# A change to a kernel

A Trainium2 kernel in raw Bass. Each change is traced through the code before it is run; then its result is given, and at the end why.

## The inputs

From the reference program:

~~~python
D_MODEL = 1024
BATCH = 1
SEQ = 256
DEPTH = 2
HEAD_DIM = 64
N_HEADS = D_MODEL // HEAD_DIM
H_FOX = N_HEADS // 2
H_NSA = N_HEADS - H_FOX
NSA_GROUPS = 2
H_MOBA = N_HEADS
D_FF = -(-(8 * D_MODEL) // (3 * 256)) * 256
ROPE_THETA = 10000.0
RMS_EPS = 1e-6
Q_BLOCK = 128
CMP_STRIDE = 16
CMP_LEN = 2 * CMP_STRIDE
CMP_HIDDEN = 4 * HEAD_DIM
SLC_BLOCK = 64
SLC_TOPN = 16
WINDOW = 512
MOBA_BLOCK = 256
MOBA_TOPK = 3
MOBA_Q_CHUNK = 32
NEG_INF = -1e30
EVEN_SPLITS = (3 * [H_FOX * HEAD_DIM] + [H_FOX] + [H_NSA * HEAD_DIM]
               + 6 * [NSA_GROUPS * HEAD_DIM] + [3 * H_NSA])
EVEN_IN = sum(EVEN_SPLITS)
EVEN_SPLIT_IDX = [int(c) for c in np.cumsum(EVEN_SPLITS)[:-1]]
DEPTH_2 = 1
HGRN_HEADS = 8
HGRN_DK = 128
HGRN_DV = D_MODEL // HGRN_HEADS
HGRN_KEY_WIDTH = HGRN_HEADS * HGRN_DK
HGRN_WIDTH = HGRN_HEADS * HGRN_DV
HGRN_CHUNK = 64
HYENA_WIDTH = D_MODEL
HYENA_SHORT = 3
HYENA_BANDS = 16
HYENA_EMB = 1 + 2 * HYENA_BANDS
HYENA_FILTER_HIDDEN = 64
def setup_inputs(seed=0):
    out = dict(first_inputs(seed))
    for name, value in second_inputs(seed + 1).items():
        if name != "x":
            out[name + "_2"] = value
    return out
def setup_inputs(seed=0):
    import zlib
    import numpy as np
    out = dict(_drawn_inputs(seed))
    spreads = {}
    factors = {'norm_mix_g_2': 8.0,
     'hgrn_lb_logits_2': 8.0,
     'hgrn_norm_g_2': 42.004,
     'hyena_conv_b_2': 28.657,
     'filt_w1_2': 3.328,
     'filt_b1_2': 8.0,
     'filt_freq1_2': 8.0,
     'filt_w2_2': 3.061,
     'filt_b2_2': 8.0,
     'filt_freq2_2': 8.0,
     'filt_w3_2': 3.058,
     'filt_decay_2': 8.0,
     'norm_ffn_g_2': 63.8,
     'norm_final_g_2': 22.893}
    for name, (base, spread) in spreads.items():
        noise = np.random.default_rng([zlib.crc32(name.encode()), seed]).standard_normal(out[name].shape)
        drawn = base * np.exp(spread * noise) if base else spread * noise
        out[name] = __import__('jax').numpy.asarray(drawn.astype(out[name].dtype))
    for name, factor in factors.items():
        out[name] = (out[name] * factor).astype(out[name].dtype)
    return out
~~~

## The kernel

This version passes the check below. Parts that the changes do not touch are left out, as marked.

~~~python
from contextlib import ExitStack
import numpy as np
import concourse.bass as bass
from concourse import mybir
ALU = mybir.AluOpType
ACT = mybir.ActivationFunctionType
F32 = mybir.dt.float32
F32R = mybir.dt.float32r
BF16 = mybir.dt.bfloat16
I32 = mybir.dt.int32
U32 = mybir.dt.uint32
AX_X = mybir.AxisListType.X
P = 128
D = 1024
KC = D // P
T = 256
TT = T // P
HD = 64
# ... lines 19 to 25 left out
NC = T // 16 - 1
# ... lines 27 to 37 left out
for _name, _n in (("fox", N_FOX), ("nsa", N_NSA), ("out0", N_OUT), ("ffn0", N_FFN), ("moba", N_MOBA),
# ... lines 39 to 52 left out
for _name, _n in (("wfg", KC * 40), ("w2k", 2 * HD), ("w2v", 2 * HD), ("pek", 16), ("pev", 16), ("bf", 1),
# ... lines 54 to 67 left out
class Own:
    def __init__(self, eng, sem, i=None, per=0, base=0):
        self.eng, self.sem, self.n, self.i, self.per, self.base = eng, sem, base, i, per, base
    def __call__(self, ins):
        self.n += 1
        ins.then_inc(self.sem, 1)
# ... lines 74 to 76 left out
def build(nc, weights, small, tables, masks, w3, decay, subkeys, gain_row, x, out):
    ctx = ExitStack()
    sems = {}
    def S(stage, what):
        name = f"{stage}_{what}"
        if name not in sems:
            sems[name] = ctx.enter_context(nc.semaphore(name))
        return sems[name]
# ... lines 85 to 102 left out
    ps = ctx.enter_context(nc.psum_tensor("ps", [P, 8, 512], F32))
# ... lines 104 to 119 left out
    hT = carve(KC, T)
# ... lines 121 to 125 left out
    def small_(name, p=P):
        a, n = SMALL[name]
        return sm[0:p, a:a + n]
# ... lines 129 to 139 left out
    YB = ps[:, 4:8, :].rearrange("p a (b t) -> p (a b) t", t=T)
    landed = [S("ring", f"landed{s}") for s in range(RING)]
    ring_used = S("ring", "used")
# ... lines 143 to 162 left out
        for tt in range(TT):
# ... lines 164 to 182 left out
        which, before = RESTS[stream]
        pe.wait_ge(S("split", which), i * per + (before + k + 1))
        return split_index(stream, k) % RING
    def split_project(pe, dst, stream, k, i=0, per=6, pre=None):
        n = slab_split(pe, stream, k, i, per)
        for c in range(KC):
            if pre is not None and c % 2 == 0:
                wait_h_split(pe, pre, c // 2 + 1)
            for t, (a, b) in enumerate(TERMS):
# ... lines 192 to 196 left out
    def split_project_rows(pe, dst, stream, k, i=0, per=6):
        n = slab_split(pe, stream, k, i, per)
        for tt in range(TT):
            for c in range(KC):
                for t, (a, b) in enumerate(TERMS):
# ... lines 202 to 210 left out
    def lead_h_scalar(act, st):
        for c in range(0, KC, 2):
            wait_h(act, st, c + 2)
            act.activation(hsplit[:, 0, c:c + 2, :], hT[:, c:c + 2, :], ACT.Copy).then_inc(S("split", "h_lead"), 1)
    def rest_h_vector(v, st, c):
        v.wait_ge(S("split", "h_lead"), HSPLITS.index(st) * 4 + c // 2 + 1)
        v.tensor_tensor(hsplit[:, 1, c:c + 2, :], hT[:, c:c + 2, :], hsplit[:, 0, c:c + 2, :],
                        ALU.subtract).then_inc(S("split", "h_rest"), 1)
    def wait_h_split(pe, st, steps=4):
# ... lines 220 to 224 left out
    def nth(st, kind=""):
# ... lines 226 to 228 left out
    def wait_h(eng, st, k=KC):
        eng.wait_ge(S("norm", "h"), KC * nth(st, "n") + k)
    def norm_scalar(act, st, src, ready, base, each, bank=7, leads=None, leads_at=3):
# ... lines 232 to 240 left out
    def norm_tensor(pe, st, bank=7):
# ... lines 242 to 246 left out
    def pre_norm_vector(v, st, g):
# ... lines 248 to 250 left out
        for c in range(KC):
            v.scalar_tensor_tensor(hT[:, c, :], xT[:, c, :], gain(g, c), rinv, ALU.mult,
# ... lines 253 to 255 left out
        if st in HSPLITS:
            rest_h_vector(v, st, KC - 2)
    def post_norm_vector(v, st, g, rests=None):
# ... lines 259 to 271 left out
    def split_columns(pe, stream, k, q, bank, i=0, per=6, pre=None):
# ... lines 273 to 275 left out
        for cc in range(2):
            c = 2 * q + cc
            for tt in range(TT):
                for t, (a, b) in enumerate(TERMS_BY_ROW):
# ... lines 280 to 285 left out
    def split_rows_output(pe, stream, k, slot, i=0, per=6, last=False):
        n = slab_split(pe, stream, k, i, per)
        for tt in range(TT):
            for t, (a, b) in enumerate(TERMS_BY_ROW):
# ... lines 290 to 375 left out
        bank = gate_bank(j)
# ... lines 377 to 412 left out
    def rows_norm_scalar(act, st, leads=None):
        steps = S("rows", "scalar")
        for tt in range(TT):
# ... lines 416 to 428 left out
        for c in range(KC):
            if c % 4 == 0:
                pe.wait_ge(S("rows", "scalar"), rows_at(st, 5, 4 + c // 4))
                pe.wait_ge(S("rows", "vector"), rows_at(st, 3, 2 + c // 4))
            for tt in range(TT):
                mm = pe.transpose(YB[:, c, tt * P:(tt + 1) * P], y_rows[:, tt, c * P:(c + 1) * P], eye)
            if c % 2:
                mm.then_inc(S("rows", "tensor"), 1)
    def rows_norm_vector(v, st, g):
        steps = S("rows", "vector")
        v.wait_ge(S("rows", "scalar"), rows_at(st, 5, 3))
        v.reciprocal(row_stats[:, 2, :], row_stats[:, 1, :]).then_inc(steps, 1)
        v.wait_ge(steps, rows_at(st, 3, 1))
        for half in range(2):
            c_ = slice(half * 512, (half + 1) * 512)
            v.tensor_scalar(y_rows[:, 1, c_], YR[:, 1, c_], row_stats[:, 2, 1:2], None, ALU.mult).then_inc(steps, 1)
        for c in range(KC):
            if c % 2 == 0:
                v.wait_ge(S("rows", "tensor"), rows_at(st, TT + KC // 2, TT + c // 2 + 1))
            ins = v.scalar_tensor_tensor(xT[:, c, :], YB[:, c, :], gain(g, c), xT[:, c, :], ALU.mult, ALU.add)
            if c % 2:
                ins.then_inc(S("norm", "x"), 1)
    SEGS = ((1, 0, T), (0, T, P))
    pos[0] = era
    attnT = carve(KC, T)
    y_rows = attnT.rearrange("p (t a) n -> p t (a n)", t=TT)
    qk_raw, qk_turn, qk_tmp = carve(2, T), carve(2, T), carve(2, T)
    vrows = carve(TT, P)
    sc_sb, pr = carve(2, 2, 384), carve(2, 2, 384)
    prT = carve(2, 2, 384)
    top, ntop, total, scale_ = carve(8), carve(8), carve(8), carve(8)
    logit, labs, lexp, lln, lf, csum = (carve(T) for _ in range(6))
    gates = carve(TT, 24)
    shared = pos[0]
    bias_q, bias_k = carve(8, T), carve(8, T)
    pos[0] = shared
    nraw, nrope = carve(4, 2 * T), carve(4, 2 * T)
    vcomp_raw = carve(2, T)
    nv = carve(4, P)
    Xk, Xv = carve(16, 2, NC), carve(16, 2, NC)
    hid, hidT = carve(2, T), carve(4, 32)
    kcT, vcmp = carve(16), carve(HD)
    cs, cp = carve(4, 16), carve(TT, 2, 32)
    ctop, csumc, cscale = carve(4), carve(4), carve(4)
    pcT = carve(T)
    att_end = pos[0]
    causal = table("causal").unsqueeze(1).to_broadcast([P, 2, 384])
    cos2 = table("cos").rearrange("p (a t) -> p a t", a=2)
    sin2 = table("sin").rearrange("p (a t) -> p a t", a=2)
    def scores_tensor(pe, q, k, bank0, bias=None):
        for hh in range(2):
            h_ = slice(HD * hh, HD * hh + HD)
            for tt, c0, keys in SEGS:
                dst = ps[:, bank0 + hh, c0:c0 + keys]
                mm = pe.matmul(dst, q[h_, tt * P:(tt + 1) * P], k[h_, 0:keys], start=True, stop=bias is None)
                if bias is not None:
                    head = bias * 2 + hh
                    mm = pe.matmul(dst, bias_q[0:16, head, tt * P:(tt + 1) * P], bias_k[0:16, head, 0:keys],
                                   start=False, stop=True)
        return mm
    def turn_probs_tensor(pe, br, bank0):
        for hh in range(2):
            for c_out, c_in in ((0, T), (P, 0), (T, P)):
                mm = pe.transpose(ps[:, bank0 + hh, c_out:c_out + P], pr[:, br, hh, c_in:c_in + P], eye)
        return mm
    def values_tensor(pe, br, v0, v1, first, last):
        for hh in range(2):
            h_ = slice(HD * hh, HD * hh + HD)
            pe.matmul(ps[h_, 7, 0:T], v0[:, h_], prT[:, br, hh, 0:T], start=first, stop=False)
            mm = pe.matmul(ps[h_, 7, P:T], v1[:, h_], prT[:, br, hh, T:T + P], start=False, stop=last)
        return mm
    BEFORE = {"fox": 0, "moba": 4}
    def pair_tensor(pe, st, s0, i, u, last, rope):
        n = i * 2 + u
        m = i * 2 + (u + BEFORE[st])
        if rope:
            pe.wait_ge(S("pair", "qk_sb"), m + 1)
            pe.matmul(ps[:, 2, :], table("rot"), qk_raw[:, :, :].rearrange("p a t -> p (a t)"), start=True,
                      stop=True).then_inc(S(st, "turned"), 1)
        project_rows(pe, ps[:, 1, 0:T].rearrange("p (a c) -> p a c", a=TT), s0 + 3 * u + 2, hT, i,
# ... lines 509 to 515 stand in the diff
        pe.wait_ge(S("pair", "probs"), m + 1)
        turn_probs_tensor(pe, 0, 5).then_inc(S("pair", "probsT"), 1)
        pe.wait_ge(S("pair", "v_sb"), m + 1)
        pe.wait_ge(S("pair", "probsT_sb"), m + 1)
        values_tensor(pe, 0, vrows[:, 0, :], vrows[:, 1, :], True, True).then_inc(S("pair", "o"), 1)
    def query_key_tensor(pe, st, s, i):
        project(pe, ps[:, 0, 0:T], s, hT, i, 6)
        project(pe, ps[:, 0, T:2 * T], s + 1, hT, i, 6).then_inc(S("pair", "qk"), 1)
    def query_key_scalar(act, st, n, rope):
        m = n + BEFORE[st]
        act.wait_ge(S("pair", "qk"), m + 1)
        if rope:
            act.activation(qk_raw[:, :, :].rearrange("p a t -> p (a t)"), ps[:, 0, :], ACT.Copy).then_inc(S("pair", "qk_sb"), 1)
        else:
            act.activation(qk_turn[:, 0, :], ps[:, 0, 0:T], ACT.Copy, scale=HD ** -0.5)
            act.activation(qk_turn[:, 1, :], ps[:, 0, T:2 * T], ACT.Copy).then_inc(S("pair", "qk_sb"), 1)
    def exps_scalar(act, br):
        for hh in range(2):
            for g, (tt, c0, keys) in enumerate(SEGS):
                m = (br * 2 + hh) * 2 + g
                ins = act.activation(pr[:, br, hh, c0:c0 + keys], sc_sb[:, br, hh, c0:c0 + keys], ACT.Exp,
                                     bias=ntop[:, m:m + 1], accum_out=total[:, m:m + 1])
        return ins
    def pair_scalar(act, st, i, u, last, rope, chunk0):
        n = i * 2 + u
        m = i * 2 + (u + BEFORE[st])
        act.wait_ge(S("pair", "v"), m + 1)
        act.activation(vrows[:, :, :].rearrange("p a c -> p (a c)"), ps[:, 1, 0:T], ACT.Copy).then_inc(S("pair", "v_sb"), 1)
        act.wait_ge(S("pair", "tops"), m + 1)
        exps_scalar(act, 0).then_inc(S("pair", "exps"), 1)
        if not last:
            query_key_scalar(act, st, n + 1, rope)
        act.wait_ge(S("pair", "o"), m + 1)
        act.activation(attnT[:, bass.ds(n + chunk0, 1), :].rearrange("p a t -> p (a t)"), ps[:, 7, 0:T],
                       ACT.Copy).then_inc(S("pair", "o_sb"), 1)
    def tops_vector(v, own, br, bank0):
        own(v.tensor_tensor(sc_sb[:, br, :, :], ps[:, bank0:bank0 + 2, 0:384], causal, ALU.add))
        m = 4 * br
        for g, (tt, c0, keys) in enumerate(SEGS):
            ins = v.tensor_reduce(top[:, m + g:m + 4:2], sc_sb[:, br, :, c0:c0 + keys], AX_X, ALU.max)
            own(ins)
        return v.tensor_scalar(ntop[:, m:m + 4], top[:, m:m + 4], -1.0, None, ALU.mult)
    def scale_probs_vector(v, br):
        for hh in range(2):
            for g, (tt, c0, keys) in enumerate(SEGS):
                m = (br * 2 + hh) * 2 + g
                p_ = pr[:, br, hh, c0:c0 + keys]
                ins = v.tensor_scalar(p_, p_, scale_[:, m:m + 1], None, ALU.mult)
        return ins
    def pair_vector(v, st, own, i, u, rope):
        n = i * 2 + u
        m = i * 2 + (u + BEFORE[st])
        if rope:
            v.wait_ge(S(st, "turned"), n + 1)
            own(v.tensor_tensor(qk_turn[:, :, :], qk_raw[:, :, :], cos2, ALU.mult))
            own(v.tensor_tensor(qk_tmp[:, :, :], ps[:, 2, :].rearrange("p (a t) -> p a t", a=2), sin2, ALU.mult))
            v.tensor_tensor(qk_turn[:, :, :], qk_turn[:, :, :], qk_tmp[:, :, :], ALU.add).then_inc(S(st, "qk_turn"), 1)
        v.wait_ge(S("pair", "scores"), m + 1)
        tops_vector(v, own, 0, 3).then_inc(S("pair", "tops"), 1)
        v.wait_ge(S("pair", "exps"), m + 1)
        own(v.reciprocal(scale_[:, 0:4], total[:, 0:4]))
        scale_probs_vector(v, 0).then_inc(S("pair", "probs"), 1)
        v.wait_ge(S("pair", "probsT"), m + 1)
        v.tensor_copy(prT[:, 0, :, :], ps[:, 5:7, 0:384]).then_inc(S("pair", "probsT_sb"), 1)
    def fox_tensor(pe, st, pre, s0):
        pe.wait_ge(S("load", "small"), 16)
# ... lines 582 to 600 stand in the diff
        act.wait_ge(S(st, "bias_steps"), 1)
        act.activation(lln[0:16, :], lexp[0:16, :], ACT.Ln).then_inc(S(st, "forget_steps"), 1)
        query_key_scalar(act, st, 0, False)
# ... lines 604 to 609 stand in the diff
        own(v.tensor_scalar(logit[0:16, :], logit[0:16, :], 0.0, None, ALU.min))
        v.wait_ge(S(st, "forget_steps"), 4)
        own(v.tensor_tensor(lf[0:16, :], logit[0:16, :], lln[0:16, :], ALU.subtract))
        own(v.memset(labs[0:16, :], 1.0))
        own(v.tensor_tensor_scan(csum[0:16, :], labs[0:16, :], lf[0:16, :], 0.0, ALU.mult, ALU.add))
        for h in range(8):
            v.tensor_scalar(bias_q[0:16, h, :], csum[0:16, :], table("cmask", 16)[:, 0:1], table("ebot", 16)[:, h:h + 1],
# ... lines 617 to 623 stand in the diff
    def moba_tensor(pe, st, pre, s0):
        wait_h(pe, pre)
        query_key_tensor(pe, st, s0, 0)
        with pe.Fori(0, 3) as i:
            for u in range(2):
                pair_tensor(pe, st, s0, i, u, False, True)
        for u in range(2):
            pair_tensor(pe, st, s0, 3, u, u == 1, True)
    def moba_scalar(act, st):
        query_key_scalar(act, st, 0, True)
        with act.Fori(0, 3) as i:
            for u in range(2):
                pair_scalar(act, st, i, u, False, True, 0)
        for u in range(2):
            pair_scalar(act, st, 3, u, u == 1, True, 0)
    def moba_vector(v, st):
        def turn(i):
            own = Own(v, S(st, "own"), i, 12)
            for u in range(2):
                pair_vector(v, st, own, i, u, True)
            own.end()
        with v.Fori(0, 3) as i:
            turn(i)
        turn(3)
    RAW = (0, "v", 1, 2, 3)
    def nsa_tensor(pe, st, s0):
        def two(bank, s, row):
            project(pe, ps[:, bank, 0:T], s, hT)
            project(pe, ps[:, bank, T:2 * T], s + 1, hT).then_inc(S(st, "raw"), 1)
        def turn(row, bank):
            pe.wait_ge(S(st, "raw_sb"), RAW.index(row) + 1)
            pe.matmul(ps[:, bank, :], table("rot"), nraw[:, row, :], start=True, stop=True).then_inc(S(st, "turned"), 1)
# ... lines 656 to 661 stand in the diff
        project_rows(pe, ps[:, 3, T:2 * T].rearrange("p (a c) -> p a c", a=TT), s0 + 7, hT).then_inc(S(st, "nv"), 1)
        turn(1, 7)
        two(4, s0 + 8, 2)
        pe.wait_ge(S(st, "rope"), 2)
        two(5, s0 + 10, 3)
        turn(2, 6)
        turn(3, 7)
        for kv, X in ((0, Xk), (1, Xv)):
            pe.wait_ge(S(st, "X"), kv + 1)
            for j in range(16):
                s = s0 + 12 + 4 * kv + j // 4
                if j % 4 == 0:
                    slab_here(pe, s)
                w = slab(s)[:, (j % 4) * T:(j % 4 + 1) * T]
                mm = pe.matmul(ps[0:2 * NC, kv, 0:T], X[:, j, :, :].rearrange("p g c -> p (g c)"), w,
                               start=(j == 0), stop=(j == 15))
                if j % 4 == 0:
                    mm.then_inc(ring_used, 1)
            mm.then_inc(S(st, "hidden"), 1)
        for kv in range(2):
            pe.wait_ge(S(st, "gelu"), kv + 1)
            for kt in range(2):
                c = (kv * 2 + kt) * 32
                mm = pe.transpose(ps[:, 2, c:c + 2 * NC], hid[0:2 * NC, kv, kt * P:(kt + 1) * P], eye[0:2 * NC, 0:2 * NC])
        mm.then_inc(S(st, "hiddenT"), 1)
        pe.wait_ge(S(st, "hiddenT_sb"), 1)
        for g in range(2):
            for kt in range(2):
                pe.matmul(ps[HD * g:HD * g + HD, 3, 0:NC], small_("w2k")[:, kt * HD:(kt + 1) * HD],
                          hidT[:, kt, g * NC:(g + 1) * NC], start=(kt == 0), stop=(kt == 1))
        for g in range(2):
            for kt in range(2):
                mm = pe.matmul(ps[32 * g:32 * g + NC, 3, HD:2 * HD], hidT[:, 2 + kt, g * NC:(g + 1) * NC],
                               small_("w2v")[:, kt * HD:(kt + 1) * HD], start=(kt == 0), stop=(kt == 1))
        mm.then_inc(S(st, "comp"), 1)
        pe.wait_ge(S(st, "comp_sb"), 1)
        pe.wait_ge(S(st, "rope"), 4)
        for j in range(4):
            q = nrope[:, 2 + j // 2, (j % 2) * T:(j % 2 + 1) * T]
            for hh in range(2):
                h_ = slice(HD * hh, HD * hh + HD)
                for g, tt in enumerate((1, 0)):
                    mm = pe.matmul(ps[:, hh, 16 * g:16 * g + NC], q[h_, tt * P:(tt + 1) * P], kcT[h_, 0:NC], start=True, stop=True)
            mm.then_inc(S(st, "cscores"), 1)
            scores_tensor(pe, q, nrope[:, 1, 0:T], 3).then_inc(S(st, "scores"), 1)
            scores_tensor(pe, q, nrope[:, 1, T:2 * T], 5).then_inc(S(st, "scores"), 1)
            pe.wait_ge(S(st, "cprobs"), j + 1)
            for g, tt in enumerate((1, 0)):
                mm = pe.transpose(ps[0:HD, 0, T + tt * P:T + (tt + 1) * P], cp[:, g, :, :].rearrange("p h c -> p (h c)"), eye)
            mm.then_inc(S(st, "cprobsT"), 1)
            for br in range(2):
                pe.wait_ge(S(st, "probs"), 2 * j + br + 1)
                turn_probs_tensor(pe, br, 1 + 2 * br).then_inc(S(st, "probsT"), 1)
            for br in range(2):
                pe.wait_ge(S(st, "probsT_sb"), 2 * j + br + 1)
                if br == 0 and j > 0:
                    pe.wait_ge(S(st, "o_sb"), j)
                values_tensor(pe, br, nv[:, 2 * br, :], nv[:, 2 * br + 1, :], br == 0, False)
            pe.wait_ge(S(st, "cprobsT_sb"), j + 1)
            for hh in range(2):
                mm = pe.matmul(ps[HD * hh:HD * hh + HD, 7, 0:T], vcmp[32 * hh:32 * hh + NC, :],
                               pcT[32 * hh:32 * hh + NC, :], start=False, stop=True)
            mm.then_inc(S(st, "o"), 1)
    def nsa_scalar(act, st):
        def take(row, bank, dst):
            act.wait_ge(S(st, "raw"), RAW.index(row) + 1)
            act.activation(dst, ps[:, bank, :], ACT.Copy).then_inc(S(st, "raw_sb"), 1)
        take(0, 0, nraw[:, 0, :])
        take("v", 1, vcomp_raw[:, :, :].rearrange("p a t -> p (a t)"))
        take(1, 2, nraw[:, 1, :])
        act.wait_ge(S(st, "nv"), 1)
        act.activation(nv[:, :, :].rearrange("p a c -> p (a c)"), ps[:, 3, :], ACT.Copy)
        take(2, 4, nraw[:, 2, :])
        take(3, 5, nraw[:, 3, :])
        for kv in range(2):
            act.wait_ge(S(st, "hidden"), kv + 1)
            act.activation(hid[0:2 * NC, kv, :], ps[0:2 * NC, kv, 0:T], ACT.Gelu_apprx_tanh).then_inc(S(st, "gelu"), 1)
        act.wait_ge(S(st, "comp"), 1)
        act.activation(kcT[:, 0:NC], ps[:, 3, 0:NC], ACT.Copy)
        act.activation(vcmp[0:NC, :], ps[0:NC, 3, HD:2 * HD], ACT.Copy)
        act.activation(vcmp[32:32 + NC, :], ps[32:32 + NC, 3, HD:2 * HD], ACT.Copy).then_inc(S(st, "comp_sb"), 1)
        for j in range(4):
            act.wait_ge(S(st, "ctops"), j + 1)
            act.activation(cs[:, :, 0:NC], cs[:, :, 0:NC], ACT.Exp).then_inc(S(st, "cexps"), 1)
            for br in range(2):
                act.wait_ge(S(st, "tops"), 2 * j + br + 1)
                exps_scalar(act, br).then_inc(S(st, "exps"), 1)
            act.wait_ge(S(st, "cprobsT"), j + 1)
            act.activation(pcT[0:HD, :], ps[0:HD, 0, T:2 * T], ACT.Copy).then_inc(S(st, "cprobsT_sb"), 1)
            act.wait_ge(S(st, "o"), j + 1)
# ... lines 752 to 757 stand in the diff
            si = sin2[:, half:half + 1, :].to_broadcast([P, 2, T])
            y = nrope[:, row, :].rearrange("p (a t) -> p a t", a=2)
            own(v.tensor_tensor(y, nraw[:, row, :].rearrange("p (a t) -> p a t", a=2), co, ALU.mult))
            own(v.tensor_tensor(qk_tmp[:, :, :], ps[:, bank, :].rearrange("p (a t) -> p a t", a=2), si, ALU.mult))
            ins = v.tensor_tensor(y, y, qk_tmp[:, :, :], ALU.add)
            ins.then_inc(S(st, "rope"), 1)
            v.wait_ge(S(st, "rope"), row + 1)
        def unfold(X, src, pe_name):
            for half in range(2):
                for jh in range(2):
                    h_ = slice(HD * half, HD * half + HD)
                    for jj in range(0, 8):
                        j = 8 * jh + jj
                        a = SMALL[pe_name][0] + j
                        ins = v.tensor_scalar(X[h_, j, :, :], strided(src, 2 * j + half, [[T, 2], [16, NC]], HD * half, HD),
                                              sm[h_, a:a + 1], None, ALU.add)
            return ins
        rope(0, 6, 1)
        unfold(Xk, nrope[:, 0, :], "pek").then_inc(S(st, "X"), 1)
        v.wait_ge(S(st, "raw_sb"), RAW.index("v") + 1)
        unfold(Xv, vcomp_raw[:, :, :].rearrange("p a t -> p (a t)"), "pev").then_inc(S(st, "X"), 1)
        rope(1, 7, 1)
        rope(2, 6, 0)
        rope(3, 7, 0)
        v.wait_ge(S(st, "hiddenT"), 1)
        v.tensor_copy(hidT[:, :, 0:2 * NC], ps[:, 2, 0:P].rearrange("p (a c) -> p a c", a=4)[:, :, 0:2 * NC]).then_inc(S(st, "hiddenT_sb"), 1)
        for j in range(4):
            v.wait_ge(S(st, "cscores"), j + 1)
            add_ = table("cmpadd").rearrange("p (a c) -> p a c", a=4)[:, :, 0:NC]
            mul_ = table("cmpmul").rearrange("p (a c) -> p a c", a=4)[:, :, 0:NC]
            c4 = cs[:, :, 0:NC]
            own(v.tensor_tensor(c4.rearrange("p (g h) c -> p g h c", g=2),
                                ps[:, 0:2, 0:32].rearrange("p h (g c) -> p g h c", g=2)[:, :, :, 0:NC],
                                add_.rearrange("p (g h) c -> p g h c", g=2), ALU.add))
            own(v.tensor_reduce(ctop[:, :], c4, AX_X, ALU.max))
            v.tensor_tensor(c4, c4, ctop[:, :].unsqueeze(2).to_broadcast([P, 4, NC]), ALU.subtract).then_inc(S(st, "ctops"), 1)
            for br in range(2):
                v.wait_ge(S(st, "scores"), 2 * j + br + 1)
                tops_vector(v, own, br, 3 + 2 * br).then_inc(S(st, "tops"), 1)
            v.wait_ge(S(st, "cexps"), j + 1)
            own(v.tensor_tensor(c4, c4, mul_, ALU.mult))
            own(v.tensor_reduce(csumc[:, :], c4, AX_X, ALU.add))
            own(v.tensor_scalar(csumc[:, :], csumc[:, :], 1e-30, None, ALU.max))
            own(v.reciprocal(cscale[:, :], csumc[:, :]))
            own(v.tensor_tensor(cscale[:, :].rearrange("p (g h) -> p g h", g=2), cscale[:, :].rearrange("p (g h) -> p g h", g=2),
                                gates[:, :, 2 * j:2 * j + 2], ALU.mult))
            v.tensor_tensor(cp[:, :, :, 0:NC], cs[:, :, 0:NC].rearrange("p (g h) c -> p g h c", g=2),
                            cscale[:, :].rearrange("p (g h) -> p g h", g=2).unsqueeze(3).to_broadcast([P, 2, 2, NC]),
                            ALU.mult).then_inc(S(st, "cprobs"), 1)
            for br in range(2):
                v.wait_ge(S(st, "exps"), 2 * j + br + 1)
                m = scale_[:, 4 * br:4 * br + 4]
                own(v.reciprocal(m, total[:, 4 * br:4 * br + 4]))
                c = 8 * (br + 1) + 2 * j
                own(v.tensor_tensor(m.rearrange("p (h g) -> p g h", g=2), m.rearrange("p (h g) -> p g h", g=2),
                                    gates[:, :, c:c + 2], ALU.mult))
                scale_probs_vector(v, br).then_inc(S(st, "probs"), 1)
            for br in range(2):
                v.wait_ge(S(st, "probsT"), 2 * j + br + 1)
                v.tensor_copy(prT[:, br, :, :], ps[:, 1 + 2 * br:3 + 2 * br, 0:384]).then_inc(S(st, "probsT_sb"), 1)
    pos[0] = era
    w3_sb = carve(2 * D)
    decay_sb = carve(2 * D)
    farg, fk, fred, fhid = carve(T), carve(T), carve(T), carve(T)
    fwin, ftaps = carve(2, 2, 512), carve(2, 2, 512)
    MAGIC = 12582912.0
    TAU1 = 6.28125
    TAU2 = float(np.float32(np.round((2 * np.pi - TAU1) * 2 ** 20) / 2 ** 20))
    TAU3 = float(np.float32(2 * np.pi - TAU1 - TAU2))
    FILTER_BLOCKS = 6
    def filter_bank(j):
        return gate_bank(j)
    def filters_tensor(pe, st, j):
        if j == 0:
            pe.wait_ge(S("load", "filter"), 32)
        if j < 2:
            w, src = (small_("fw1", 33), table("zT", 33)) if j == 0 else (small_("fw2", 64), fhid[0:64, :])
            if j:
                pe.wait_ge(S(st, "hid"), 1)
            pe.matmul(ps[0:64, filter_bank(j), 0:T], w, src, start=True, stop=True).then_inc(S(st, "pre"), 1)
# ... lines 838 to 865 left out
    def filters_vector(v, own, st, j):
        if j < 2:
            v.wait_ge(S(st, "pre"), j + 1)
            fv = small_("fvec", 64)
            ins = v.tensor_scalar(farg[0:64, :], ps[0:64, filter_bank(j), 0:T], fv[:, 2 * j:2 * j + 1],
                                  fv[:, 2 * j + 1:2 * j + 2], ALU.add, ALU.mult)
            ins.then_inc(S(st, "read"), 1)
# ... lines 873 to 879 left out
        elif j < FILTER_BLOCKS:
# ... lines 881 to 888 left out
            ins = v.scalar_tensor_tensor(ftap[:, 1, :], f1, table("tapmask")[:, pt:pt + 1], w1, ALU.mult, ALU.mult)
            ins.then_inc(S(st, "read"), 1)
# ... lines 891 to 917 left out
    def split_eighth(pe, dst, stream, k, c):
# ... lines 919 to 921 left out
        for t, (a, b) in enumerate(TERMS):
# ... lines 923 to 927 left out
    def values_eighth(pe, stream, k, q, c):
# ... lines 929 to 931 left out
        if c % 2 == 0:
            cc, tt = divmod(c // 2, TT)
            for t, (a, b) in enumerate(TERMS_BY_ROW):
# ... lines 935 to 958 left out
        mm = split_eighth(pe, hgrn_input(j), st, k, c)
# ... lines 960 to 1000 left out
    def mix_scalar(act, st, h, l):
# ... lines 1002 to 1008 left out
        for x_ in range(2):
            ins = act.activation(strided(mixed, (l % 2 * 2 + x_) * T, [[2 * size, n], [size, 2], [1, size]]),
                                 strided(qakb, x_ * 2 * T, [[2 * size, n], [T + size, 2], [1, size]]), ACT.Copy)
        ins.then_inc(S(st, "mixed"), 1)
    def hgrn_in0_scalar(act, st, h):
        act.wait_ge(S(st, "in0"), h + 1)
        act.activation(sig_q[:, :], ps[:, 0, 0:T], ACT.Sigmoid)
        act.activation(sig_f[:, 1, :], ps[:, 0, T:2 * T], ACT.Sigmoid)
        act.activation(sig_n[:, 0, :], ps[:, 0, T:2 * T], ACT.Sigmoid, scale=-1.0)
    def hgrn_in1_scalar(act, st, h):
        act.wait_ge(S(st, "in1"), h + 1)
        act.activation(sig_f[:, 0, :], ps[:, 1, 0:T], ACT.Sigmoid)
        act.activation(sig_n[:, 1, :], ps[:, 1, 0:T], ACT.Sigmoid, scale=-1.0).then_inc(S(st, "gates"), 1)
    def hgrn_in2_scalar(act, st, h):
        act.wait_ge(S(st, "in2"), h + 1)
        act.activation(sig_og[:, :], ps[:, 2, 0:T], ACT.Sigmoid)
        act.activation(gate_a[:, h, :], ps[:, 2, T:2 * T], ACT.Sigmoid).then_inc(S(st, "staged"), 1)
# ... lines 1026 to 1077 left out
    def hgrn_gates_vector(v, own, st, h):
        v.wait_ge(S(st, "gates"), h + 1)
# ... lines 1080 to 1090 left out
    def keep_vector(v, st, h, k):
# ... lines 1092 to 1095 left out
        if k == 0:
            ins = v.tensor_tensor(diag, src, eye.unsqueeze(1).to_broadcast([P, 2, P]), ALU.mult)
        else:
            ins = v.copy_predicated(diag, level_masks[:, k - 1, :].unsqueeze(1).to_broadcast([P, 2, P]), src)
        ins.then_inc(S(st, "kept"), 1)
# ... lines 1101 to 1126 left out
    def hgrn_vector(v, own, st):
        pre = Own(v, S(st, "lb"))
        l2 = small_("lbl").rearrange("p (a h) -> p a h", a=2)
# ... lines 1130 to 1152 left out
    def hgrn_norm_vector(v, own, st):
# ... lines 1154 to 1156 left out
        own(v.scalar_tensor_tensor(f(oall), f(oall), small_("hg"), f(merged), ALU.mult, ALU.mult))
# ... lines 1158 to 1176 left out
        mm = split_project(pe, hyena_input(k), "hgrn", N_HGRN + s + k, i, 12)
# ... lines 1178 to 1217 left out
    def hyena_stage_scalar(act, st, n, part):
# ... lines 1219 to 1223 left out
        if part == 2:
            act.activation(gate_b[:, bass.ds(n, 1), :].rearrange("p a t -> p (a t)"), ps[:, 7, T:2 * T],
                           ACT.Sigmoid).then_inc(S(st, "gate_b"), 1)
# ... lines 1227 to 1279 left out
    def hyena_vector(v, st):
        def gates(n, parity):
# ... lines 1282 to 1286 left out
            for q in range(3):
                b_ = sm[:, bass.ds(n + (SMALL["convb"][0] + q * KC), 1)]
                ins = v.tensor_scalar(cv[:, q, :], hy[:, q, 1:T + 1], w(q, 1), b_, ALU.mult, ALU.add)
            own(ins)
            for q in range(3):
                ins = v.scalar_tensor_tensor(cv[:, q, :], hy[:, q, 0:T], w(q, 0), cv[:, q, :], ALU.mult, ALU.add)
            own(ins)
            for q in range(3):
                ins = v.scalar_tensor_tensor(cv[:, q, :], hy[:, q, 2:T + 2], w(q, 2), cv[:, q, :], ALU.mult, ALU.add)
            own(ins)
# ... lines 1297 to 1300 left out
        def tile(n, parity, last):
# ... lines 1302 to 1309 left out
            if not last:
                gates(n + 1, 1 - parity)
# ... lines 1312 to 1316 left out
        gates(0, 0)
# ... lines 1318 to 1431 left out
        for tt in range(TT):
# ... lines 1433 to 1435 left out
        for tt in range(TT):
# ... lines 1437 to 1516 left out
    def hot_vector(v, st, b):
# ... lines 1518 to 1521 left out
        for k in range(4):
            t = 4 * b + k
            ins = v.tensor_scalar(hots[:, b % 2, 0, k, :], ps_iota, picks[:, 0, t:t + 1], picks[:, 2, t:t + 1],
                                  ALU.is_equal, ALU.mult)
        ins.then_inc(S(st, "hot"), 1)
# ... lines 1527 to 1578 left out
        for tt in range(TT):
# ... lines 1580 to 1587 left out
        for tt in range(TT):
# ... lines 1589 to 1591 left out
        for tt in range(TT):
# ... lines 1593 to 1601 left out
        for tt in range(TT):
# ... lines 1603 to 1650 left out
        which, before = RESTS["peer"]
        sp.wait_ge(S("split", which), before + N_PEER - RING + 1)
        load_slab(N_SLABS, bass.AP(gain_row.tensor, gain_row.offset, [[0, P], [1, D]]))
        for tt in range(TT):
# ... lines 1655 to 1658 left out
    def _(pe):
# ... lines 1660 to 1662 left out
        fox_tensor(pe, "fox", "n0", B0["fox"])
# ... lines 1664 to 1690 left out
    def _(act):
# ... lines 1692 to 1694 left out
        fox_scalar(act, "fox")
# ... lines 1696 to 1720 left out
    def _(v):
# ... lines 1722 to 1726 left out
        v.tensor_copy(gains_sb[:, :], small_("gains")).then_inc(S("load", "made"), 1)
# ... lines 1728 to 1732 left out
        fox_vector(v, own, "fox")
# ... lines 1734 to 1761 left out
def shape_tables():
# ... lines 1763 to 1784 left out
    for g, tt in enumerate((1, 0)):
# ... lines 1786 to 1819 left out
def pack(a):
# ... lines 1821 to 1870 left out
    for h in range(HH):
        for at, n in enumerate((0, 1, 2, 4, 8)):
# ... lines 1873 to 1891 left out
    wfg = np.concatenate([o["f"], o["f"], gp], 1)
    put("wfg", wfg.reshape(KC, P, 40).transpose(1, 0, 2).reshape(P, -1))
# ... lines 1894 to 1930 left out
~~~

## The check

Each version is built for the chip and then run in the instruction-level simulator with its race detector on. The run must end, and the outputs must be finite and agree with the reference within bounds. A version can fail by a data race, a semaphore race, a deadlock, NaN or inf, wrong values, a read of memory that it has not written, or a refusal by the build. The simulator fills memory that was never written with NaN and refuses most reads of bytes that still belong to an earlier tile.

## Change 1, to the kernel above

~~~diff
--- before.py
+++ after.py
@@ -509,7 +509,9 @@
                      6).then_inc(S("pair", "v"), 1)
         pe.wait_ge(S(st, "qk_turn") if rope else S("pair", "qk_sb"), (n if rope else m) + 1)
         if not rope:
-            pe.wait_ge(S(st, "bias_steps"), 2)
+            if n == 0:
+                gate_logits_tensor(pe, st)
+            pe.wait_ge(S(st, "bias_steps"), 2 + min(n, 1))
         scores_tensor(pe, qk_turn[:, 0, :], qk_turn[:, 1, :], 3, None if rope else n).then_inc(S("pair", "scores"), 1)
         if not last:
             query_key_tensor(pe, st, s0 + 3 * (u + 1), i)
@@ -582,19 +584,20 @@
         for k in range(KC):
             wait_h(pe, pre, k + 1)
             mm = pe.matmul(ps[0:16, 6, 0:T], small_("wfg")[:, k * 40:k * 40 + 16], hT[:, k, :], start=(k == 0), stop=(k == KC - 1))
-        for g, tt in enumerate((1, 0)):
-            for k in range(KC):
-                mm = pe.matmul(ps[:, 6, T + 32 * g:T + 32 * g + 24], hT[:, k, tt * P:(tt + 1) * P],
-                               small_("wfg")[:, k * 40 + 16:k * 40 + 40], start=(k == 0), stop=(k == KC - 1))
         mm.then_inc(S(st, "logits"), 1)
         query_key_tensor(pe, st, s0, 0)
         for i in range(2):
             for u in range(2):
                 pair_tensor(pe, st, s0, i, u, i == 1 and u == 1, False)
+    def gate_logits_tensor(pe, st):
+        for g, tt in enumerate((1, 0)):
+            for k in range(KC):
+                mm = pe.matmul(ps[:, 2, 32 * g:32 * g + 24], hT[:, k, tt * P:(tt + 1) * P],
+                               small_("wfg")[:, k * 40 + 16:k * 40 + 40], start=(k == 0), stop=(k == KC - 1))
+        mm.then_inc(S(st, "logits"), 1)
     def fox_scalar(act, st):
         act.wait_ge(S(st, "logits"), 1)
         act.activation(logit[0:16, :], ps[0:16, 6, 0:T], ACT.Identity, bias=small_("bf", 16)).then_inc(S(st, "forget_steps"), 1)
-        act.activation(gates[:, :, :], ps[:, 6, T:T + 64].rearrange("p (a c) -> p a c", a=2)[:, :, 0:24], ACT.Sigmoid)
         act.activation(labs[0:16, :], ps[0:16, 6, 0:T], ACT.Abs, bias=small_("bf", 16)).then_inc(S(st, "forget_steps"), 1)
         act.wait_ge(S(st, "forget_steps"), 2)
         act.activation(lexp[0:16, :], labs[0:16, :], ACT.Exp, scale=-1.0).then_inc(S(st, "forget_steps"), 1)
@@ -604,6 +607,9 @@
         for i in range(2):
             for u in range(2):
                 pair_scalar(act, st, i, u, i == 1 and u == 1, False, 0)
+        act.wait_ge(S(st, "logits"), 2)
+        act.activation(gates[:, :, :], ps[:, 2, 0:64].rearrange("p (a c) -> p a c", a=2)[:, :, 0:24],
+                       ACT.Sigmoid).then_inc(S(st, "gates"), 1)
     def fox_vector(v, own, st):
         v.wait_ge(S(st, "forget_steps"), 3)
         v.tensor_scalar(lexp[0:16, :], lexp[0:16, :], 1.0, None, ALU.add).then_inc(S(st, "bias_steps"), 1)
@@ -617,7 +623,8 @@
                             ALU.mult, ALU.add)
             ins = v.tensor_scalar(bias_k[0:16, h, :], csum[0:16, :], table("cmask", 16)[:, 1:2],
                                   table("etop", 16)[:, h:h + 1], ALU.mult, ALU.add)
-        ins.then_inc(S(st, "bias_steps"), 1)
+            if h in (1, 7):
+                ins.then_inc(S(st, "bias_steps"), 1)
         for i in range(2):
             for u in range(2):
                 pair_vector(v, st, own, i, u, False)
@@ -656,6 +663,7 @@
         pe.wait_ge(S("pair", "o_sb"), 4)
         two(0, s0, 0)
         two(1, s0 + 2, "v")
+        pe.wait_ge(S("fox", "gates"), 1)
         two(2, s0 + 4, 1)
         turn(0, 6)
         project_rows(pe, ps[:, 3, 0:T].rearrange("p (a c) -> p a c", a=TT), s0 + 6, hT)
@@ -752,6 +760,7 @@
             act.activation(attnT[:, 4 + j, :], ps[:, 7, 0:T], ACT.Copy).then_inc(S(st, "o_sb"), 1)
     def nsa_vector(v, own, st):
         own(v.memset(cp[:, :, :, :], 0.0))
+        v.wait_ge(S("fox", "gates"), 1)
         def rope(row, bank, half):
             v.wait_ge(S(st, "turned"), row + 1)
             co = cos2[:, half:half + 1, :].to_broadcast([P, 2, T])
~~~

### Trace

1. Hunks in order.
 - `pair_tensor`: for the non-rope stage, `gate_logits_tensor` runs at n = 0, and the `bias_steps` wait becomes 2 at n = 0 and 3 afterwards.
 - `fox_tensor`: the gate matmuls leave bank 6 columns T.., and `logits` now rises after the 16-row group.
 - New `gate_logits_tensor`: writes bank 2, columns 0:24 and 32:56, and raises `logits` again.
 - `fox_scalar`: the gates Sigmoid moves from between Identity and Abs to after the four pairs, reads bank 2, waits `logits` 2 and raises `fox_gates`.
 - `fox_vector`: `bias_steps` rises at h = 1 and at h = 7.
 - `nsa_tensor`: waits `fox_gates` 1 before `two(2, ...)`.
 - `nsa_vector`: waits `fox_gates` 1 after the memset of `cp`.

2. `pe.wait_ge(S(st, "bias_steps"), 2 + min(n, 1))`. The increments come from VectorE: value 1 on the `lexp` add, value 2 on `bias_k` of h = 1, value 3 on `bias_k` of h = 7. The waits are 2, 3, 3, 3 for n = 0, 1, 2, 3. ScalarE waits for 1. The total of 3 meets the largest wait. All increments come from one engine in queue order, so no other increment can meet a wait early.
 In moba `n` may be an expression of a loop register. Would `min(n, 1)` break there? Moba passes rope True, and both new uses of n sit under `if not rope`. In fox, i and u are Python integers.

3. Which heads does n = 0 read? `head = bias * 2 + hh` gives 0 and 1. At value 2 the vector queue has issued bias_q and bias_k for h = 0, then for h = 1, with the increment on the last of these. The increment fires on completion of that instruction. Do the three before it also have their writes landed? The Trainium skill's ScalarE, VectorE and GpSimd queues are strict FIFO, and its VectorE page describes the pipe draining before the next op starts, so the fourth op's completion follows the earlier ones. Its warning about that drain concerns an immediately following vector read without a semaphore, whereas the reader here is TensorE behind a completion increment.
 Then n = 1 reads heads 2 and 3, n = 2 reads 4 and 5, n = 3 reads 6 and 7, all behind 3. While TensorE reads heads 0 and 1, VectorE writes heads 2 to 7 of `carve(8, T)`, which are different bytes.

4. Starting n = 0 scores early lets TensorE write banks 3 and 4 while VectorE is in the bias loop. That loop touches only SBUF: `csum`, tables, `bias_q`, `bias_k`. VectorE first touches banks 3 and 4 in `tops_vector`, after `scores` m + 1. ScalarE meanwhile reads bank 0 or bank 1 behind `qk` and `v`. No bank is shared.
 After scores n = 0, TensorE projects the next q and k into bank 0. ScalarE's read of bank 0 ended before `qk_sb` 1, which was waited for. ScalarE rewrites `qk_turn` only after `tops` 1, which follows `scores` 1.

5. `logits` counting. `mm` after the first k loop is the k = 7 matmul of the 16-row group, so value 1 means `ps[0:16, 6, 0:T]` is finished. The skill's TensorE page has matmuls completing in program order. Value 2 comes from the g = 1, k = 7 matmul in bank 2. ScalarE waits for 1 at the start and 2 at the end. Both increments come from one queue.
 Could TensorE now overwrite bank 6 while ScalarE reads it for Identity or Abs? Its next write to bank 6 is `turn_probs_tensor(pe, 0, 5)` at n = 0, after `probs` 1, which needs `exps` 1, behind both reads in the scalar queue.

6. Bank 2 at n = 0. Is another group or reader there? In fox the banks are 0 for q and k, 1 for v, 3 and 4 for scores, 5 and 6 for turned probabilities, 7 for output. The rotation into `ps[:, 2, :]` is under `if rope`. The printed default bank for norms is 7; the n0 call itself is left out, but `wait_h` on all KC pieces puts TensorE behind that norm's output.
 Group g = 0 runs eight matmuls and stops; then g = 1 starts and clears written-bits of the whole bank. Group 0 has no further accumulating matmul, and its data survives, since clearing affects only bits. Both groups write 128 partitions with disjoint columns. The operands are SBUF `hT` and `wfg`, with 24 output columns. Legal.

7. `hT` is now read later. All KC steps were waited for in the first loop, and the same `hT` serves every fox and nsa projection, so its contents must still be present at pair 0. `small` is covered by the `load_small` wait. No slab is consumed, so ring counts are unchanged.

8. The late Sigmoid: `ps[:, 2, 0:64]` viewed as a = 2, c = 32 and cut to 0:24 selects columns 0:24 and 32:56, exactly those written. g = 0 holds tt = 1 and g = 1 holds tt = 0, the same order as before. Unwritten columns 24:32 are cut away. The output `gates` keeps its shape and has its own carve, outside the shared area that starts at `shared`.
 The removal between Identity and Abs takes no wait with it: Abs reads bank 6 itself, and `forget_steps` still reaches 4 through Identity, Abs, Exp and Ln.

9. Next writer of bank 2: nsa `two(2, ...)`, behind `fox_gates` 1. The projections in banks 0 and 1 before it do not meet bank 2. Does bank 0 or bank 1 clash with anything? ScalarE read them before pair output 4, and TensorE waits for `o_sb` 4. So the WAR on bank 2 is held by the new wait.
 Later bank 2 users, such as the `take(1, 2, ...)` read and the hidden transposes, come behind that write.

10. Readers of `gates`: vector products with `gates[:, :, 2 * j:2 * j + 2]` and `gates[:, :, c:c + 2]` in nsa. The old ordering came through `forget_steps`; the new wait sits before all of them. The memset before the wait touches only `cp`. The semaphore name is `fox_gates`; `S(st, "gates")` elsewhere uses the HGRN stage, so the increments do not mix. There is one increment and two waits for 1.

11. Cycle check. The Sigmoid needs `logits` 2, issued at pair 0, so it is met well before ScalarE reaches it. Fox pair 3's `o_sb` is raised before the Sigmoid, so `o_sb` 4 does not depend on it. TensorE in nsa waits on ScalarE, which at that point waits on nothing TensorE has yet to issue. At pair 0, TensorE waits for `bias_steps` 2, which VectorE reaches through Ln, needing only `logits` 1. No cycle.
 One semaphore is added; the total is in left-out lines.

12. Aliasing: `nraw` shares the bias area. ScalarE's first write there follows nsa `raw` 1, issued after all bias reads on TensorE, and TensorE had passed `bias_steps` 3, so vector bias writes are behind too.

13. No fault follows from any step. The riskiest new access is nsa's write of bank 2 against the late Sigmoid read, closed by `pe.wait_ge(S("fox", "gates"), 1)`. Next is the early read of heads 0 and 1, closed by the increment at h = 1. The forecast is a pass, with residual doubt over left-out uses of bank 2 and the semaphore total.

Verdict before the run: it passes the check (chance of passing: 91 in 100).

### Result

The version passed the check. It also gave the right result on a Trainium2 chip.

## Why change 1 passed

A near version failed with a data race:

~~~text
PsumBankConflict: PSUM bank conflict (core 0): PE WRITE(ps) and the earlier Activation READ(ps) both use PSUM bank 2, partitions 0-31, and nothing orders them: the earlier instruction is Activation instruction #42 and engine PE is only synchronized with Activation instructions through #41.
Prior Instruction I-8330 : ACT Activation wait:S[fox_logits]>=2 out=[dt.float32@work_set+24300:[[32768, 128], [1, 48]]] in=[dt.float32@ps_set+1024:[[4096, 128], [32, 2], [1, 24]], 0, 1, 0] func=ActivationFunctionType.Sigmoid  update:S[fox_gates]++1
[cut]
~~~

From that version to this one:

~~~diff
--- before.py
+++ after.py
@@ -664,4 +664,5 @@
         two(0, s0, 0)
         two(1, s0 + 2, "v")
+        pe.wait_ge(S("fox", "gates"), 1)
         two(2, s0 + 4, 1)
         turn(0, 6)
~~~

The easiest place to break is PSUM bank 2. The gate logits moved there, and their Sigmoid now runs on ScalarE after all four fox pairs. The nsa stage soon writes the same bank through `two(2, s0 + 4, 1)`.

The older wait, `pe.wait_ge(S("pair", "o_sb"), 4)`, does not cover the Sigmoid, because the fourth `o_sb` increment sits on the attnT copy issued just before it. The near version lacked `pe.wait_ge(S("fox", "gates"), 1)` in `nsa_tensor`. Its message names Activation instruction #42, a Sigmoid that waits `fox_logits` 2 and reads `ps_set+1024`, which is bank 2. It says PE is synchronized only through #41, likely the copy that raises `o_sb` to 4. The message does not identify the PE write, which is likely the first projection matmul of `two(2, ...)`.

The added wait closes this, since the Sigmoid itself raises `fox_gates`. The rule comes from the message and the PSUM page: two engines on one bank and quadrant need an order between them. ScalarE queue order alone gives TensorE none.

The early scores are held separately. `bias_steps` 2 rises on `bias_k` of head 1, and pair 0 reads heads 0 and 1 only. Later pairs wait for 3, after head 7.

The trace in hindsight. The forecast was right. Step 9 decided it: it put the next bank 2 writer behind `fox_gates`, and step 13 named that pair as the riskiest access, which is the pair the near version left open. Step 9 did not spell out why `o_sb` 4 falls short, though step 11 notes that this increment comes before the Sigmoid. Two doubts rested on left-out lines: other uses of bank 2 (step 6) and the semaphore total (step 11). The pass settles the build's semaphore count and shows no conflict on bank 2 in this run. The correct chip result is reported separately from the simulator pass.

To carry over. When a PSUM read is moved later on its engine, check that the next TensorE write to that bank waits, directly or through a chain of waits, for an increment on that read itself or on a later compute instruction or drain of the reader's queue, not only on an instruction issued before it.
